# Attention scores on float32r hi/lo operands: split key and query buffers, their producers on ScalarE and VectorE, the score matmuls, and later zero fills on GpSimd

A Trainium2 kernel in raw Bass, reviewed for correctness before it was run.

## The reference

~~~python
import jax, jax.numpy as jnp
from jax import lax
import numpy as np
D_MODEL = 1024
BATCH = 1
SEQ = 512
DEPTH = 1
GRID_W = 64
HEAD_DIM = 64
ATTN_HEADS = 8
ATTN_KV_HEADS = 2
ATTN_GROUP = ATTN_HEADS // ATTN_KV_HEADS
ROPE_THETA = 10000.0
Q_BLOCK = 128
HGRN_HEADS = 8
HGRN_KEY_DIM = 64
HGRN_VAL_DIM = 64
HGRN_CHUNK = 32
ATTN_WIDTH = ATTN_HEADS * HEAD_DIM
KV_WIDTH = ATTN_KV_HEADS * HEAD_DIM
HGRN_KW = HGRN_HEADS * HGRN_KEY_DIM
HGRN_VW = HGRN_HEADS * HGRN_VAL_DIM
D_FF = 2816
NORM_EPS = 1e-6
IN_SPLITS = (ATTN_WIDTH, KV_WIDTH, KV_WIDTH, HGRN_KW, HGRN_KW, HGRN_KW, HGRN_VW, HGRN_VW, D_MODEL, D_MODEL)
IN_WIDTH = 3 * KV_WIDTH + ATTN_WIDTH - KV_WIDTH + 3 * HGRN_KW + 2 * HGRN_VW + 2 * D_MODEL
kernel_name = "hybrid_gqa_axial_hgrn2_macaron"
def rmsnorm(x, g):
    x32 = x.astype(jnp.float32)
    y = x32 * lax.rsqrt(jnp.mean(x32 * x32, axis=-1, keepdims=True) + NORM_EPS)
    return (y * g.astype(jnp.float32)).astype(x.dtype)
def swiglu(h, w_gate, w_up, w_down):
    return (jax.nn.silu(h @ w_gate) * (h @ w_up)) @ w_down
def split_columns(p):
    offsets = [int(o) for o in np.cumsum(IN_SPLITS)[:-1]]
    return jnp.split(p, offsets, axis=-1)
def axial_rope_tables(seq_len):
    rows = seq_len // GRID_W
    row = jnp.repeat(jnp.arange(rows, dtype=jnp.float32), GRID_W)
    col = jnp.tile(jnp.arange(GRID_W, dtype=jnp.float32), rows)
    n_freq = HEAD_DIM // 4
    inv = ROPE_THETA ** (-jnp.arange(n_freq, dtype=jnp.float32) / n_freq)
    ang = jnp.concatenate([row[:, None] * inv, col[:, None] * inv], axis=-1)
    return jnp.cos(ang), jnp.sin(ang)
def apply_rope(x, cos, sin):
    x32 = x.astype(jnp.float32)
    x1, x2 = jnp.split(x32, 2, axis=-1)
    c = cos[:, None, :]
    s = sin[:, None, :]
    return jnp.concatenate([x1 * c - x2 * s, x2 * c + x1 * s], axis=-1).astype(x.dtype)
def axial_gqa_attention(q, k, v, q_g, k_g, cos, sin):
    B, S, _ = q.shape
    q = apply_rope(rmsnorm(q.reshape(B, S, ATTN_HEADS, HEAD_DIM), q_g), cos, sin)
    k = apply_rope(rmsnorm(k.reshape(B, S, ATTN_KV_HEADS, HEAD_DIM), k_g), cos, sin)
    v = v.reshape(B, S, ATTN_KV_HEADS, HEAD_DIM)
    q = (q * (HEAD_DIM ** -0.5)).reshape(B, S // Q_BLOCK, Q_BLOCK, ATTN_KV_HEADS, ATTN_GROUP, HEAD_DIM)
    q_blocks = jnp.moveaxis(q, 1, 0)
    def attend(qb):
        s = jnp.einsum('bqgrd,bkgd->bgrqk', qb, k).astype(jnp.float32)
        p = jax.nn.softmax(s, axis=-1).astype(v.dtype)
        return jnp.einsum('bgrqk,bkgd->bqgrd', p, v)
    o = lax.map(attend, q_blocks)
    return jnp.moveaxis(o, 0, 1).reshape(B, S, ATTN_WIDTH)
def gated_scan_chunked(q, k, v, log_f):
    B, H, S, Dk = q.shape
    Dv = v.shape[-1]
    C = HGRN_CHUNK
    N = S // C
    q, k, v, log_f = [t.astype(jnp.float32).reshape(B, H, N, C, t.shape[-1]) for t in (q, k, v, log_f)]
    b = jnp.cumsum(log_f, axis=3)
    b_mid = b[:, :, :, C // 2 - 1:C // 2, :]
    b_last = b[:, :, :, C - 1:, :]
    scores = jnp.einsum('bhntd,bhnsd->bhnts', q * jnp.exp(b - b_mid), k * jnp.exp(b_mid - b))
    lower = jnp.tril(jnp.ones((C, C), dtype=bool))
    scores = jnp.where(lower, scores, 0.0)
    o_intra = jnp.einsum('bhnts,bhnse->bhnte', scores, v)
    contrib = jnp.einsum('bhnsd,bhnse->bhnde', k * jnp.exp(b_last - b), v)
    decay = jnp.exp(b_last[:, :, :, 0, :])
    def step(state, inp):
        dec, add = inp
        return dec[..., None] * state + add, state
    _, states_in = lax.scan(step, jnp.zeros((B, H, Dk, Dv), jnp.float32),
                            (jnp.moveaxis(decay, 2, 0), jnp.moveaxis(contrib, 2, 0)))
    states_in = jnp.moveaxis(states_in, 0, 2)
    o_inter = jnp.einsum('bhntd,bhnde->bhnte', q * jnp.exp(b), states_in)
    return (o_intra + o_inter).reshape(B, H, S, Dv)
def hgrn2_bidirectional(q, f_fwd, f_bwd, i, g, lb, norm_g):
    B, S, _ = q.shape
    def heads(t, d):
        return t.reshape(B, S, HGRN_HEADS, d).transpose(0, 2, 1, 3)
    qh = heads(jax.nn.silu(q), HGRN_KEY_DIM)
    vh = heads(i, HGRN_VAL_DIM)
    def direction(f_logits, lb_dir, reverse):
        f = lb_dir + (1.0 - lb_dir) * jax.nn.sigmoid(f_logits.astype(jnp.float32))
        kh = heads(1.0 - f, HGRN_KEY_DIM)
        lfh = heads(jnp.log(f), HGRN_KEY_DIM)
        ts = (qh, kh, vh, lfh)
        if reverse:
            ts = tuple(jnp.flip(t, axis=2) for t in ts)
        o = gated_scan_chunked(*ts)
        return jnp.flip(o, axis=2) if reverse else o
    o = direction(f_fwd, lb[0], False) + direction(f_bwd, lb[1], True)
    o = rmsnorm(o.transpose(0, 2, 1, 3), norm_g.reshape(HGRN_HEADS, HGRN_VAL_DIM))
    o = o.reshape(B, S, HGRN_VW) * jax.nn.silu(g.astype(jnp.float32))
    return o.astype(g.dtype)
def setup_inputs(seed: int = 0) -> dict:
    key = jax.random.key(seed)
    ks = jax.random.split(key, 20)
    f32 = jnp.float32
    def w(k, shape, fan_in):
        return jax.random.normal(k, shape, f32) * (fan_in ** -0.5)
    def gain(k, shape):
        return 1.0 + 0.02 * jax.random.normal(k, shape, f32)
    return {
        "x": jax.random.normal(ks[0], (BATCH, SEQ, D_MODEL), f32),
        "ffn1_norm_g": gain(ks[1], (DEPTH, D_MODEL)),
        "ffn1_w_gate": w(ks[2], (DEPTH, D_MODEL, D_FF), D_MODEL),
        "ffn1_w_up": w(ks[3], (DEPTH, D_MODEL, D_FF), D_MODEL),
        "ffn1_w_down": w(ks[4], (DEPTH, D_FF, D_MODEL), D_FF),
        "mix_norm_g": gain(ks[5], (DEPTH, D_MODEL)),
        "w_in": w(ks[6], (DEPTH, D_MODEL, IN_WIDTH), D_MODEL),
        "q_norm_g": gain(ks[7], (DEPTH, HEAD_DIM)),
        "k_norm_g": gain(ks[8], (DEPTH, HEAD_DIM)),
        "hgrn_lb_logits": 0.1 * jax.random.normal(ks[9], (2, DEPTH + 1, HGRN_KW), f32),
        "hgrn_out_norm_g": gain(ks[10], (DEPTH, HGRN_VW)),
        "w_branch_attn": w(ks[11], (DEPTH, ATTN_WIDTH, D_MODEL), ATTN_WIDTH),
        "w_branch_hgrn": w(ks[12], (DEPTH, HGRN_VW, D_MODEL), HGRN_VW),
        "w_out": w(ks[13], (DEPTH, D_MODEL, D_MODEL), D_MODEL),
        "ffn2_norm_g": gain(ks[14], (DEPTH, D_MODEL)),
        "ffn2_w_gate": w(ks[15], (DEPTH, D_MODEL, D_FF), D_MODEL),
        "ffn2_w_up": w(ks[16], (DEPTH, D_MODEL, D_FF), D_MODEL),
        "ffn2_w_down": w(ks[17], (DEPTH, D_FF, D_MODEL), D_FF),
        "final_norm_g": gain(ks[18], (D_MODEL,)),
    }
def reference(x, ffn1_norm_g, ffn1_w_gate, ffn1_w_up, ffn1_w_down, mix_norm_g, w_in,
              q_norm_g, k_norm_g, hgrn_lb_logits, hgrn_out_norm_g, w_branch_attn,
              w_branch_hgrn, w_out, ffn2_norm_g, ffn2_w_gate, ffn2_w_up, ffn2_w_down,
              final_norm_g):
    S = x.shape[1]
    cos, sin = axial_rope_tables(S)
    lb_all = jnp.cumsum(jax.nn.softmax(hgrn_lb_logits.astype(jnp.float32), axis=1), axis=1)
    for l in range(DEPTH):
        x = x + 0.5 * swiglu(rmsnorm(x, ffn1_norm_g[l]), ffn1_w_gate[l], ffn1_w_up[l], ffn1_w_down[l])
        h = rmsnorm(x, mix_norm_g[l])
        aq, ak, av, hq, hff, hfb, hi, hg, ga, gb = split_columns(h @ w_in[l])
        y_attn = axial_gqa_attention(aq, ak, av, q_norm_g[l], k_norm_g[l], cos, sin) @ w_branch_attn[l]
        y_hgrn = hgrn2_bidirectional(hq, hff, hfb, hi, hg, lb_all[:, l, :], hgrn_out_norm_g[l]) @ w_branch_hgrn[l]
        merged = jax.nn.sigmoid(ga) * y_attn + jax.nn.sigmoid(gb) * y_hgrn
        x = x + merged @ w_out[l]
        x = x + 0.5 * swiglu(rmsnorm(x, ffn2_norm_g[l]), ffn2_w_gate[l], ffn2_w_up[l], ffn2_w_down[l])
    return rmsnorm(x, final_norm_g)
_drawn_inputs = setup_inputs
def setup_inputs(seed=0):
    import zlib
    import numpy as np
    out = dict(_drawn_inputs(seed))
    spreads = {}
    factors = {'ffn1_norm_g': 5.869,
     'mix_norm_g': 5.759,
     'q_norm_g': 8.0,
     'k_norm_g': 8.0,
     'hgrn_lb_logits': 8.0,
     'hgrn_out_norm_g': 8.0,
     'ffn2_norm_g': 7.548,
     'final_norm_g': 2.91}
    for name, (base, spread) in spreads.items():
        noise = np.random.default_rng([zlib.crc32(name.encode()), seed]).standard_normal(out[name].shape)
        drawn = base * np.exp(spread * noise) if base else spread * noise
        out[name] = __import__('jax').numpy.asarray(drawn.astype(out[name].dtype))
    for name, factor in factors.items():
        out[name] = (out[name] * factor).astype(out[name].dtype)
    return out
~~~

## The kernel before

This version passed the check below.

Parts that the change does not touch are left out, as marked.

~~~python
from contextlib import ExitStack
import numpy as np
import concourse.bass as bass
from concourse import mybir
F32 = mybir.dt.float32
F32R = mybir.dt.float32r
I32 = mybir.dt.int32
U32 = mybir.dt.uint32
ALU = mybir.AluOpType
ACT = mybir.ActivationFunctionType
AX = mybir.AxisListType
P = 128
D, S, FF = 1024, 512, 2816
HD = 64
NH, NKV = 8, 2
HH = 8
CHUNK = 32
SUPER = 2 * CHUNK
NSUP = S // SUPER
EPS = 1e-6
ROOT_D = D ** -0.5
KT = D // P
FT = FF // P
ST = S // P
UW = KT * P
DW = FT // 2 * P
RAW_SLOTS, W_SLOTS, AHEAD = 2, 4, 3
PAIRS = HH // 2
LINE = 256
STREAMS = [("up1", 2 * FT, UW), ("down1", 2 * KT, DW), ("proj", 26, UW), ("gates", 2 * KT, UW),
           ("branch", KT, UW),
           ("wout", KT, UW), ("up2", 2 * FT, UW), ("down2", FT, UW)]
BASE, WIDTH = {}, []
for _name, _count, _width in STREAMS:
    BASE[_name] = len(WIDTH)
    WIDTH += [_width] * _count
UNITS = len(WIDTH)
PROJ = ([("av", 0), ("ak", 0)] + [("aq", t) for t in range(4)] + [("hi", t) for t in range(4)]
        + [("hf", h) for h in range(4)] + [("hq", t) for t in range(4)]
        + [("hf", h) for h in range(4, HH)] + [("hg", t) for t in range(4)])
V_TILES = {i: w for w, i in enumerate(i for i, (kind, _) in enumerate(PROJ) if kind in ("av", "hi"))}
FIRST_ITEM = 9
GATES_ATTN, GATES_SILU, GATES_TILE = [0, 1], [2, 3, 4], [[5], [6], [7], [8], [9], [10, 11], [12], [13]]
GATE_PLACES = ([("x", n) for n in range(6)] + [("hq", 0), ("spare", 0), ("hgate", 0), ("hq", 1), ("hq", 2), ("hgate", 1),
               ("k_in0", 0), ("hq", 3), ("hgate", 2), ("k_in1", 0)])
GATES_LAST = [14, 15]
TILES = 2 * PAIRS
SCRATCH = 2048
ITEMS = 4 * ST
MIX_CONSTS = [("cos", S), ("sin", S), ("keep", S), ("mask", 2 * P), ("head_mean", P)]
MIX_COLS = sum(w for _, w in MIX_CONSTS)
def build(nc, xT_in, up1, down1, proj, gates, branch, wout, up2, down2, mix_const, small_const, gains, gain_row, lb_logits, x_spill, out):
    with ExitStack() as ctx:
        def sb(name, shape, dt=F32):
            return ctx.enter_context(nc.sbuf_tensor(name, shape, dt))
        def sem(name):
            return ctx.enter_context(nc.semaphore(name))
        small = sb("small", [P, 2 * P])
# ... lines 59 to 79 left out
        REGION = 110 * 1024
# ... lines 81 to 97 left out
        hq, hgate = at("hq", 32, [P, 4, S]), at("hgate", 40, [P, 4, S])
        v_h = at("v_h", 48, [P, ST, S])
        consts = at("consts", 56, [P, MIX_COLS])
        c = {}
        col = 0
        for name, width in MIX_CONSTS:
            c[name] = consts[:, col:col + width]
            col += width
        qk = at("qk", 64, [P, 5, S])
        v_a = at("v_a", 74, [P, ST, P])
        prob = at("prob", 76, [P, 2, S])
        prob_t = at("prob_t", 80, [P, 2, ST, P])
        q_cos = prob
        q_swap = [at("q_swap0", 16, [P, S]), at("q_swap1", 18, [P, S])]
        v_tmp = at("v_tmp", 85, [P, S])
        q_sq, q_ms, q_rs, q_t = (at(n, 87 + 2 * i, [P, S]) for i, n in enumerate(("q_sq", "q_ms", "q_rs", "q_t")))
        silu_tmp = [q_sq, q_ms, q_rs, q_t]
        k_in = [at("k_in0", 64, [P, S]), sq_sum]
        b_cum = [at("b_cum0", 66, [P, S]), at("b_cum1", 68, [P, S])]
        q_pad = [at("q_pad0", 78, [P, 7, S])[:, 0:7:6, :], xT[:, 6:8, :]]
        k_sc = [at("k_sc0", 70, [P, S]), at("k_sc1", 72, [P, S])]
        q_sc, k_end = at("q_sc", 74, [P, S]), at("k_end", 76, [P, S])
        k_nat = [at("k_nat0", 80, [P, ST, P]), at("k_nat1", 88, [P, ST, P])]
        kq_far = at("kq_far", 82, [P, NSUP, 2, CHUNK])
        state = [at("state0", 84, [P, HD, NSUP]), at("state1", 86, [P, HD, NSUP])]
        sc_m = [at("sc_m0", 96, [P, 2, S]), at("sc_m1", 100, [P, 2, S])]
        decay = [at("decay0", 104, [P, S])[:], at("decay1", 106, [P, S])[:]]
        spare = at("spare", 108, [P, 1, S])
        o_ms, o_rs = at("o_ms", 92, [P, S]), at("o_rs", 94, [P, S])
        o_t = at("o_t", 56, [P, S])
        o_u = at("o_u", 58, [P, S])
# ... lines 129 to 132 left out
        ps = ctx.enter_context(nc.psum_tensor("ps", [P, 8, S], F32))
        UP_BANKS, RES_BANKS, MEAN_BANK, Y_BANKS = (0, 2), 4, 6, (6, 7)
        XT_BANKS, TOK_BANKS = (4, 5, 7), (4, 0)
        raw_loaded = [sem(f"raw_loaded{i}") for i in range(RAW_SLOTS)]
        x_loaded = [sem(f"x_loaded{n}") for n in range(KT)]
        const_loaded, small_loaded, mix_loaded = sem("const_loaded"), sem("small_loaded"), sem("mix_loaded")
        hi_done, lo_done, unit_done = sem("hi_done"), sem("lo_done"), sem("unit_done")
        x_done, sq_done, sum_done = sem("x_done"), sem("sq_done"), sem("sum_done")
        hh_done, h_done, mean_done = sem("hh_done"), sem("h_done"), sem("mean_done")
        rv_done, rln_done, ry_done, rs_done = sem("rv_done"), sem("rln_done"), sem("ry_done"), sem("rs_done")
        gate_read, up_read, sig_done = sem("gate_read"), sem("up_read"), sem("sig_done")
        prod_done, act_done, ghi_done, glo_done = sem("prod_done"), sem("act_done"), sem("ghi_done"), sem("glo_done")
        dve_seq, act_seq, pool_seq = sem("dve_seq"), sem("act_seq"), sem("pool_seq")
        lb_loaded, lb_exp, lb_ready = sem("lb_loaded"), sem("lb_exp"), sem("lb_ready")
        proj_read = sem("proj_read")
        vt_done, vn_done = sem("vt_done"), sem("vn_done")
        qsq_done, qms_done, qeps_done, qr_done = sem("qsq_done"), sem("qms_done"), sem("qeps_done"), sem("qr_done")
        cos_done = sem("cos_done")
        qn_done, rope_done = sem("qn_done"), sem("rope_done")
        qswap_done = [sem(f"qswap_done{i}") for i in range(2)]
        s_done, nm_done, p_done, pt_done = sem("s_done"), sem("nm_done"), sem("p_done"), sem("pt_done")
        pta_done, ptb_done, pv_done = sem("pta_done"), sem("ptb_done"), sem("pv_done")
        inv_done, pn_done, yahi_done, yalo_done = sem("inv_done"), sem("pn_done"), sem("yahi_done"), sem("yalo_done")
        fs_done, sl_done, sil_done = sem("fs_done"), sem("sl_done"), sem("sil_done")
        k_done, lf_done, b_done = sem("k_done"), sem("lf_done"), sem("b_done")
        d1_done, d3_done = sem("d1_done"), sem("d3_done")
        fd_done, fac_done, kfar_done, qfar_done = sem("fd_done"), sem("fac_done"), sem("kfar_done"), sem("qfar_done")
        e5_done = sem("e5_done")
        e1_done, e2_done, e3_done, e4_done = sem("e1_done"), sem("e2_done"), sem("e3_done"), sem("e4_done")
        qs_done, ks_done, ke_done, qe_done = sem("qs_done"), sem("ks_done"), sem("ke_done"), sem("qe_done")
        sc_done, scm_done, kt_done, kn_done = sem("sc_done"), sem("scm_done"), sem("kt_done"), sem("kn_done")
        zero_done, con_done, state_done = sem("zero_done"), sem("con_done"), sem("state_done")
        o_done, osq_done, oms_done = sem("o_done"), sem("osq_done"), sem("oms_done")
        ocp_done, pad_zeroed = sem("ocp_done"), sem("pad_zeroed")
# ... lines 167 to 177 left out
        FIRST_UNITS, PARTS, PART, WARM, WARM_BANK = 2, 4, UW // 4, 11, 7
        PART_BEHIND = [1, 3, 4]
        RAW_CREDIT, W_CREDIT, BANK_CREDIT = RAW_SLOTS, W_SLOTS, 2
# ... lines 181 to 184 left out
        def _(sp):
# ... lines 186 to 206 left out
            for name, count, width in STREAMS:
                if name == "proj":
                    for i in range(count):
                        if 8 <= i <= 12:
                            m = i - 8
                            sp.wait_ge(qn_done, m + 1)
                            if m >= 2:
                                sp.wait_ge(rope_done, m - 1)
                            for at_row in range(0, P, 32):
                                sp.dma_start(q_swap[m % 2][at_row:at_row + 32, :],
                                             qk[at_row ^ 32:(at_row ^ 32) + 32, m, :]).then_inc(qswap_done[m % 2], 16)
                        sp.wait_ge(lo_done, BASE[name] + i + 1)
                        sp.dma_start(raw[:, i % 2, 0:width], proj[i, :, :]).then_inc(raw_loaded[i % 2], 16)
# ... lines 220 to 230 left out
                sp.dma_start(out[t, :, S:D], x_tok[:, t, S:D]).then_inc(out_stored, 16)
            sp.wait_ge(out_stored, 16 * 2 * ST)
        @block.gpsimd
        def _(pool):
            nc.gpsimd.memset(g_lo[:, 0, :].bitcast(F32), 0.0).then_inc(warm_ready, 1)
            def accumulate(first, a):
                pool.wait_ge(sq_done, a + 1)
                if first:
                    nc.gpsimd.tensor_copy(sq_sum[:], sq[:]).then_inc(sum_done, 1)
                else:
                    pool.wait_ge(sum_done, a)
                    nc.gpsimd.tensor_tensor(sq_sum[:], sq_sum[:], sq[:], ALU.add).then_inc(sum_done, 1)
            pool.wait_ge(mean_done, 1)
            for n in range(KT):
                accumulate(n == 0, 8 + n)
            for d in range(2):
                nc.gpsimd.memset(decay[d], 0.0).then_inc(zero_done, 1)
            for masked in sc_m:
                nc.gpsimd.memset(masked[:], 0.0).then_inc(zero_done, 1)
            pool.wait_ge(mix_loaded, 16)
            for m in range(5):
                pool.wait_ge(qn_done, m + 1)
                if m >= 2:
                    pool.wait_ge(rope_done, m - 1)
                nc.gpsimd.tensor_tensor(q_cos[:, m % 2, :], qk[:, m, :], c["cos"], ALU.mult).then_inc(cos_done, 1)
            supers = lambda t: t.rearrange("p (n c) -> p n c", c=SUPER)
            def to_end(u):
                pool.wait_ge(b_done, u + 1)
                b3 = supers(b_cum[u % 2][:])
                if u >= 2:
                    pool.wait_ge(kfar_done, u - 1)
                upper, lower = (b3[:, :, 16:33:16], b3[:, :, 32:49:16]) if u % 2 else (b3[:, :, 31:48:16], b3[:, :, 15:32:16])
                nc.gpsimd.tensor_tensor(fac[:, u % 2, :, :], upper, lower, ALU.subtract).then_inc(fd_done, 1)
                if u == 0:
                    pool.wait_ge(pt_done, 2 * ITEMS)
                else:
                    pool.wait_ge(kt_done, u)
                end = b3[:, :, 0 if u % 2 else SUPER - 1]
                nc.gpsimd.tensor_tensor(supers(k_end[:]), end.unsqueeze(2).to_broadcast([P, NSUP, SUPER]), b3,
                                        ALU.subtract).then_inc(d3_done, 1)
            def query(u):
                pool.wait_ge(e1_done, u + 1)
                pool.wait_ge(sil_done, u // 2 + 1)
                nc.gpsimd.tensor_tensor(q_sc[:], q_sc[:], hq[:, u // 2, :], ALU.mult).then_inc(qs_done, 1)
                pool.wait_ge(qs_done, u + 1)
                pool.wait_ge(fac_done, u + 1)
                late = 1 - u % 2
                nc.gpsimd.tensor_tensor(kq_far[:, :, late, :], supers(q_sc[:])[:, :, CHUNK * late:CHUNK * (late + 1)],
                                        fac[:, u % 2, :, late].unsqueeze(2).to_broadcast([P, NSUP, CHUNK]), ALU.mult).then_inc(qfar_done, 1)
            def key_to_end(u):
                pool.wait_ge(e3_done, u + 1)
                pool.wait_ge(k_done, u + 1)
                nc.gpsimd.tensor_tensor(k_end[:], k_end[:], k_in[u % 2][:], ALU.mult).then_inc(ke_done, 1)
            def gate_outputs(t):
                pool.wait_ge(osq_done, t + 1)
                pool.wait_ge(sil_done, HH)
                nc.gpsimd.tensor_tensor(o_t[:], o_t[:], hgate[:, t, :], ALU.mult).then_inc(og_done, 1)
            pool.wait_ge(spilled, 16)
            nc.gpsimd.memset(q_pad[1], 0.0).then_inc(pad_zeroed, 1)
            pool.wait_ge(sil_done, HH)
            pool.wait_ge(pt_done, 2 * ITEMS)
            nc.gpsimd.memset(q_pad[0], 0.0).then_inc(pad_zeroed, 1)
            to_end(0)
            query(0)
            key_to_end(0)
            pool.wait_ge(sil_done, HH)
            pool.wait_ge(pv_done, ITEMS)
            for masked in k_nat:
                nc.gpsimd.memset(masked[:], 0.0).then_inc(zero_done, 1)
            to_end(1)
            for u in range(TILES - 1):
# ... lines 302 to 307 left out
            gate_outputs(PAIRS - 1)
            pool.wait_ge(mean_done, 2)
            for n in range(KT):
                accumulate(n == 0, 16 + n)
            pool.wait_ge(grow_loaded, 16)
            for t in range(ST):
                pool.wait_ge(tsq_done, t + 1)
                nc.gpsimd.tensor_tensor(x_tok[:, t, 0:S], x_tok[:, t, 0:S], out_gain[:, 0:S], ALU.mult).then_inc(tgain_done, 1)
        @block.scalar
        def _(act):
            A = nc.scalar.activation
# ... lines 319 to 326 left out
            def split_hi(cst, it=0, width=None):
# ... lines 328 to 332 left out
                act.wait_ge(unit_done, cst + 1 + 4 * it)
                A(w_hi[:, cst % 4, 0:width], raw[:, cst % 2, 0:width], ACT.Copy).then_inc(hi_done, 1)
            def x_tile(r, it, q, split):
                n = 2 * it + q
# ... lines 337 to 343 left out
            def x_to_tokens(groups):
                for g in groups:
                    act.wait_ge(xt_done, g + 1)
                    A(x_tok[:, g // 2, S * (g % 2):S * (g % 2 + 1)], ps[:, XT_BANKS[g % 3], :], ACT.Copy).then_inc(xtok_done, 1)
            def down_tokens():
                base = BASE["down2"]
# ... lines 350 to 357 left out
                for t in range(ST):
# ... lines 359 to 368 left out
                    act.wait_ge(tgain_done, t + 1)
                    A(x_tok[:, t, 0:S], x_tok[:, t, 0:S], ACT.Copy, scale=tok_y[:, t:t + 1]).then_inc(out_act, 1)
                act.wait_ge(out_act, ST)
                act.dma_start(out[ST - 1, :, 0:S], x_tok[:, ST - 1, 0:S]).then_inc(out_stored, 16)
            def rms_estimate(m):
                act.wait_ge(mean_done, m + 1)
                A(sq[:], ps[:, MEAN_BANK, :], ACT.Copy, scale=1.0 / D, bias=EPS).then_inc(rv_done, 1)
                act.wait_ge(rv_done, m + 1)
                A(rs[:], sq[:], ACT.Ln).then_inc(rln_done, 1)
                act.wait_ge(rln_done, m + 1)
                A(rs[:], rs[:], ACT.Exp, scale=-0.5).then_inc(ry_done, 1)
            def ffn(k):
                base, f0 = BASE[f"up{k}"], FT * (k - 1)
                def up_body(it, first=False, groups=()):
                    for q in range(2):
                        if q:
# ... lines 385 to 393 left out
                        act.wait_ge(act_done, f + 1)
                        A(g_hi[:, 2 * it + q, :], un[:], ACT.Copy).then_inc(ghi_done, 1)
                if k == 1:
                    up_body(0, True)
# ... lines 398 to 420 left out
            def first_parts(h):
                part = slice(PART * h, PART * (h + 1))
                for i in range(FIRST_UNITS):
                    act.wait_ge(raw_loaded[i] if h == PARTS - 1 else part_loaded[h][i], 16)
                    A(w_hi[:, i, part], raw[:, i, part], ACT.Copy).then_inc(first_hi, 1)
            first_parts(0)
            act.wait_ge(const_loaded, 16)
            for n in range(KT):
                act.wait_ge(x_loaded[n], 16)
                A(h_hi[:, n, :], xT[:, n, :], ACT.Copy, scale=gain[:, n:n + 1]).then_inc(hh_done, 1)
                if n in PART_BEHIND:
                    first_parts(PART_BEHIND.index(n) + 1)
            for n in range(KT):
                if n >= 3:
                    act.wait_ge(sum_done, n - 1)
                A((sq, un)[n % 2][:] if n else sq_sum[:], xT[:, n, :], ACT.Square).then_inc(sq_done, 1)
                if n == 2:
                    split_hi(2)
            ffn(1)
            def prob_t_copy(q):
                act.wait_ge(pt_done, 2 * q + 1)
                if q:
                    act.wait_ge(pv_done, q)
                A(prob_t[:, 0, :, :].rearrange("p a b -> p (a b)"), ps[:, 4, :], ACT.Copy).then_inc(pta_done, 1)
            def exp_scores(q):
                for a in range(2):
                    act.wait_ge(nm_done, 2 * q + 1 + a)
                    if q:
                        act.wait_ge(pt_done, 2 * q - 1 + a)
                    A(prob[:, a, :], ps[:, 2 + a, :], ACT.Exp, bias=neg_max[:, q, a:a + 1],
                      accum_out=prob_sum[:, q, a:a + 1]).then_inc(p_done, 1)
            def normalize_probs(q):
                act.wait_ge(inv_done, q + 1)
                for a in range(2):
                    A(prob[:, a, :], prob[:, a, :], ACT.Copy, scale=inv_sum[:, q, a:a + 1]).then_inc(pn_done, 1)
            def y_hi(t):
                act.wait_ge(pv_done, 4 * t + 4)
                A(ya_hi[:, t, :], ps[:, Y_BANKS[t % 2], :], ACT.Copy).then_inc(yahi_done, 1)
            def sigmoids():
                act.wait_ge(proj_read, len(PROJ) + BANK_CREDIT)
# ... lines 461 to 470 left out
            base = BASE["proj"]
            for i, (kind, t) in enumerate(PROJ):
                if i == 2:
                    act.wait_ge(lb_ready, 1)
                    A(lbt[:], lbt[:], ACT.Exp).then_inc(lb_exp, 1)
                if 3 <= i <= 7:
                    m = i - 3
                    act.wait_ge(qms_done, m + 1)
                    if m:
                        act.wait_ge(qn_done, m)
                    A(q_ms[:], ps[:, 4, :], ACT.Copy, bias=EPS).then_inc(qeps_done, 1)
                    act.wait_ge(qeps_done, m + 1)
                    A(q_rs[:], q_ms[:], ACT.Ln).then_inc(act_seq, 1)
                    act.wait_ge(act_seq, m + 1)
                    A(q_rs[:], q_rs[:], ACT.Exp, scale=-0.5).then_inc(qr_done, 1)
                if 0 <= i - FIRST_ITEM - 1 < ITEMS:
                    normalize_probs(i - FIRST_ITEM - 1)
                for n in {0: (0, 1), 1: ()}.get(i, (i,)):
                    split_hi(base + n + AHEAD)
                if i == 0:
                    rms_estimate(1)
                if kind in ("ak", "aq"):
                    m = i - 1
                    act.wait_ge(proj_read, i + 1 + BANK_CREDIT)
                    if m:
                        act.wait_ge(qms_done, m)
                    A(q_sq[:], qk[:, m, :], ACT.Square).then_inc(qsq_done, 1)
                w = V_TILES.get(i - 1)
                if w is not None:
                    act.wait_ge(vt_done, w + 1)
                    vt = ps[:, 7, :].rearrange("p (a b) -> p a b", b=P)
                    A(v_a[:] if w == 0 else v_h[:, :, P * (w - 1):P * w], vt, ACT.Copy).then_inc(vn_done, 1)
                q = i - FIRST_ITEM
                if q >= 6 and q % 4 == 2:
# ... lines 505 to 510 left out
            def log_f(u):
# ... lines 512 to 514 left out
                else:
                    act.wait_ge(s_done, 2 * ITEMS)
                act.wait_ge(fs_done, u + 1)
                A(k_in[u % 2][:], forget[:, u, :], ACT.Identity, bias=one_minus_lb[:, u:u + 1],
                  scale=lb_minus_one[:, u:u + 1]).then_inc(k_done, 1)
                A(forget[:, u, :], forget[:, u, :], ACT.Ln, bias=lb[:, u:u + 1], scale=one_minus_lb[:, u:u + 1]).then_inc(lf_done, 1)
            def exponentials(u):
                act.wait_ge(d1_done, u + 1)
                if u == 0:
                    act.wait_ge(pv_done, ITEMS)
                    act.wait_ge(zero_done, 4)
                if u:
                    act.wait_ge(sc_done, u)
# ... lines 528 to 539 left out
                A(decay[u % 2].rearrange("p (e n) -> p e n", n=NSUP)[:, :, n],
                  ends.unsqueeze(1).to_broadcast([P, HD, NSUP - 1]), ACT.Exp).then_inc(e5_done, 1)
                act.wait_ge(e5_done, u + 1)
                A(b[:], b[:], ACT.Exp).then_inc(e4_done, 1)
            def norm_exp(t):
                act.wait_ge(oms_done, t + 1)
                A(o_ms[:], ps[:, 6, :], ACT.Copy, bias=EPS).then_inc(oeps_done, 1)
                act.wait_ge(oeps_done, t + 1)
                A(o_rs[:], o_ms[:], ACT.Ln).then_inc(act_seq, 1)
# ... lines 549 to 552 left out
            def yb_hi(t):
                act.wait_ge(on_done, t + 1)
                A(yb[:, 2 * t, :], o_u[:], ACT.Copy).then_inc(ybhi_done, 1)
            def keys_to_sbuf(u):
                act.wait_ge(kt_done, u + 1)
                if u:
                    act.wait_ge(con_done, u)
                else:
                    act.wait_ge(zero_done, 6)
                for b, tokens in enumerate(head_rows):
                    A(k_nat[b][tokens, :, :].rearrange("p j c -> p (j c)"), ps[tokens, 6, :], ACT.Copy).then_inc(kn_done, 1)
            def outputs_to_sbuf(t):
                act.wait_ge(o_done, 2 * t + 2)
                if t:
                    act.wait_ge(on_done, t)
                for a, rows in enumerate(head_rows):
                    out = o_t[rows, :].rearrange("p (j b c) -> p j b c", b=2, c=P)
                    for b, from_rows in enumerate(head_rows):
                        A(out[:, :, b, :], ps[from_rows, 7, 2 * P * a:2 * P * (a + 1)].rearrange("p (j c) -> p j c", c=P),
                          ACT.Copy).then_inc(ocp_done, 1)
                act.wait_ge(ocp_done, 4 * t + 4)
                A(o_ms[:], o_t[:], ACT.Square).then_inc(osq_done, 1)
# ... lines 575 to 631 left out
        def _(dve):
            V = nc.vector
# ... lines 634 to 660 left out
            def h_tile(r, it, q):
                n = 2 * it + q
                dve.wait_ge(hh_done, 8 * r + n + 1)
                stt(h_lo[:, n, :], xT[:, n, :], gain[:, bass.ds(8 * r + n, 1)], h_hi[:, n, :].bitcast(F32),
                    ALU.mult, ALU.subtract).then_inc(h_done, 1)
            def residual(r, it, q, done, factor):
                n = 2 * it + q
# ... lines 668 to 701 left out
            def ffn(k):
                base, f0 = BASE[f"up{k}"], FT * (k - 1)
                def up_body(it, first=False):
                    for q in range(2):
                        f = f0 + 2 * it + q
# ... lines 707 to 722 left out
                        dve.wait_ge(ghi_done, f + 1)
                        tt(g_lo[:, 2 * it + q, :], un[:], g_hi[:, 2 * it + q, :].bitcast(F32), ALU.subtract).then_inc(glo_done, 1)
                        dve.wait_ge(glo_done, f + 1)
                up_body(0, True)
# ... lines 727 to 745 left out
            def first_parts(h):
                part = slice(PART * h, PART * (h + 1))
                for i in range(FIRST_UNITS):
                    dve.wait_ge(first_hi, FIRST_UNITS * h + i + 1)
                    tt(w_lo[:, i, part], raw[:, i, part], w_hi[:, i, part].bitcast(F32), ALU.subtract).then_inc(first_lo, 1)
            def first_sum(n):
                dve.wait_ge(sq_done, n + 1)
                dve.wait_ge(sum_done, n)
                tt(sq_sum[:], sq_sum[:], (sq, un)[n % 2][:], ALU.add).then_inc(sum_done, 1)
            first_parts(0)
            for n in range(KT):
                h_tile(0, 0, n)
                if n in PART_BEHIND:
                    first_parts(PART_BEHIND.index(n) + 1)
            dve.wait_ge(sq_done, 1)
            dve.sem_inc(sum_done, 1)
            first_sum(1)
            split_lo(2)
            for n in range(2, KT):
                first_sum(n)
            ffn(1)
            def y_lo(t):
                dve.wait_ge(yahi_done, t + 1)
                tt(ya_lo[:, t, :], ps[:, Y_BANKS[t % 2], :], ya_hi[:, t, :].bitcast(F32), ALU.subtract).then_inc(yalo_done, 1)
            def inverse_sums(q):
                dve.wait_ge(p_done, 2 * q + 2)
                V.reciprocal(inv_sum[:, q, :], prob_sum[:, q, :]).then_inc(inv_done, 1)
            def attention_step(q):
                if 0 <= q - 1 < ITEMS:
                    dve.wait_ge(pt_done, 2 * q)
                    V.tensor_copy(prob_t[:, 1, :, :].rearrange("p a b -> p (a b)"), ps[:, 5, :]).then_inc(ptb_done, 1)
                if 0 <= q < ITEMS:
                    for a in range(2):
                        dve.wait_ge(s_done, 2 * q + 1 + a)
                        V.reduce_max(neg_max[:, q, a:a + 1], ps[:, 2 + a, :], AX.X, negate=True).then_inc(nm_done, 1)
            def lower_bound():
                dve.wait_ge(lb_loaded, 16)
                link(tt(lb[:], lbl[:, 0, :], lbl[:, 1, :], ALU.max))
                tt(lbt[:, 0, :], lbl[:, 0, :], lb[:], ALU.subtract)
                tt(lbt[:, 1, :], lbl[:, 1, :], lb[:], ALU.subtract).then_inc(lb_ready, 1)
                V.tensor_scalar(gq8[:], gain[:, 32:33], HD ** -0.5, None, ALU.mult)
                dve.wait_ge(lb_exp, 1)
# ... lines 788 to 800 left out
            for i, (kind, t) in enumerate(PROJ):
# ... lines 802 to 819 left out
                w = V_TILES.get(i)
                if w:
                    dve.wait_ge(vt_done, w)
                dst = {"av": v_tmp[:], "hi": v_tmp[:], "ak": qk[:, 0, :], "aq": qk[:, min(1 + t, 4), :], "hf": forget[:, t, :],
                       "hq": hq[:, t % 4, :], "hg": hgate[:, t % 4, :]}[kind]
                dve.wait_ge(unit_done, base + i + 1 + W_CREDIT)
                tt(dst, ps[:, i % 2, :], rs[:], ALU.mult).then_inc(proj_read, 1)
                if 4 <= i <= 8:
                    m = i - 4
                    dve.wait_ge(mix_loaded, 16)
                    dve.wait_ge(qswap_done[m % 2], 64 * (m // 2 + 1))
                    link(tt(q_t[:], q_swap[m % 2][:], c["sin"], ALU.mult))
                    dve.wait_ge(cos_done, m + 1)
                    tt(qk[:, m, :], q_cos[:, m % 2, :], q_t[:], ALU.add).then_inc(rope_done, 1)
                    dve.wait_ge(rope_done, m + 1)
                attention_step(i - FIRST_ITEM)
            gate_base = BASE["gates"]
            def gate_lo(g):
                split_lo(gate_base + g + AHEAD)
            def gate_evac(g):
                if g == 0:
                    dve.wait_ge(spilled, 16)
                dve.wait_ge(unit_done, gate_base + g + 1 + W_CREDIT)
                tt(gate_at[g], ps[:, g % 2, :], rs[:], ALU.mult).then_inc(proj_read, 1)
            chunks = lambda t: t.rearrange("p (n c) -> p n c", c=CHUNK)
            supers = lambda t: t.rearrange("p (n c) -> p n c", c=SUPER)
            def cumulate(u):
                b, turn = b_cum[u % 2], slice(None, None, -1 if u % 2 else 1)
                dve.wait_ge(lf_done, u + 1)
                V.tensor_tensor_scan(b[:, turn], c["keep"], forget[:, u, turn], 0.0, ALU.mult, ALU.add).then_inc(b_done, 1)
                dve.wait_ge(b_done, u + 1)
                b3 = chunks(b[:])
                mid = b3[:, :, CHUNK // 2 if u % 2 else CHUNK // 2 - 1]
                tt(chunks(k_sc[u % 2][:]), b3, mid.unsqueeze(2).to_broadcast([P, 2 * NSUP, CHUNK]), ALU.subtract).then_inc(d1_done, 1)
            def normalize(t):
                dve.wait_ge(oy_done, t + 1)
# ... lines 856 to 860 left out
            def yb_lo(t):
                dve.wait_ge(ybhi_done, t + 1)
                tt(yb[:, 2 * t + 1, :], o_u[:], yb[:, 2 * t, :].bitcast(F32), ALU.subtract).then_inc(yblo_done, 1)
                dve.wait_ge(yblo_done, t + 1)
            def query_key(u):
# ... lines 866 to 873 left out
            def query_from_edge(u):
# ... lines 875 to 879 left out
                for a, rows in enumerate(head_rows):
                    tt(q_pad[u % 2][rows, a, :], b_cum[u % 2][rows, :], hq[rows, u // 2, :], ALU.mult).then_inc(qe_done, 1)
            def mask_scores(u):
                dve.wait_ge(sc_done, u + 1)
# ... lines 884 to 889 left out
            def scan_states(u):
# ... lines 891 to 895 left out
                con, flat = ps[:, 4 + u % 2, :], state[u % 2][:].rearrange("p e n -> p (e n)")
                V.tensor_tensor_scan(flat[:, turn], decay[u % 2][:, turn], con[:, turn], 0.0, ALU.mult, ALU.add).then_inc(state_done, 1)
            g0, g1 = GATES_ATTN
            dve.wait_ge(s_done, 2 * ITEMS)
            gate_evac(g0)
            for j in range(HH):
# ... lines 902 to 916 left out
            gate_evac(g4)
            dve.wait_ge(zero_done, 4)
            for u in range(TILES):
                t, odd = u // 2, u % 2
# ... lines 921 to 967 left out
        def _(pe):
            T = nc.tensor
# ... lines 970 to 983 left out
            def mean(m):
                pe.wait_ge(sum_done, 8 * m + 8)
                if m == 0:
                    pe.wait_ge(small_loaded, 16)
                T.matmul(ps[:, MEAN_BANK, :], ones, sq_sum[:], start=True, stop=True).then_inc(mean_done, 1)
            def x_transposes(g):
                t, half = g // 2, g % 2
# ... lines 991 to 994 left out
                ins.then_inc(xt_done, 1)
            def token_products(t, half, slot, kp, last=False):
                rows = slice(P * t, P * (t + 1))
                for i in range(2):
# ... lines 999 to 1044 left out
            def ffn(k):
                base, f0, m = BASE[f"up{k}"], FT * (k - 1), 2 * (k - 1)
                def up_body(it, first=False, groups={}):
                    for q in range(2):
                        if first and k == 1 and q == 0:
# ... lines 1050 to 1069 left out
                base = BASE["down1"]
                def down_body(it, first=False):
                    for q in range(2):
                        pe.wait_ge(x_done, 2 * it + q + 1)
                        for w in range(2):
                            cst = base + 2 * q + w
                            pe.wait_ge(lo_done, cst + 4 * it + 1 + RAW_CREDIT)
                            wait = (lambda j: pe.wait_ge(glo_done, f0 + FT // 2 * w + j + 1)) if first and q == 0 else None
                            product(RES_BANKS + q, cst % 4, FT // 2, lambda j: g_hi[:, FT // 2 * w + j, :],
                                    lambda j: g_lo[:, FT // 2 * w + j, :], wait, start=w == 0, stop=w == 1).then_inc(unit_done, 1)
                down_body(0, True)
                with pe.Fori(1, KT // 2) as it:
                    down_body(it)
            pe.wait_ge(warm_ready, 1)
            for _ in range(WARM):
                T.matmul(ps[:, WARM_BANK, :], g_lo[:, 0, 0:P], g_lo[:, 0, :], start=True, stop=True)
            ffn(1)
            base = BASE["proj"]
            def scores(q):
                t, qt = q // 4, q % 4
                if q == 0:
                    pe.wait_ge(rope_done, 5)
                for a in range(2):
                    if q:
                        pe.wait_ge(p_done, 2 * q - 1 + a)
                    rows = slice(HD * a, HD * (a + 1))
                    T.matmul(ps[:, 2 + a, :], qk[rows, 1 + t, P * qt:P * (qt + 1)], qk[rows, 0, :],
                             start=True, stop=True).then_inc(s_done, 1)
            def prob_transposes(q):
                for a, ev in ((0, pta_done), (1, ptb_done)):
                    pe.wait_ge(pn_done, 2 * q + 1 + a)
                    if q:
                        pe.wait_ge(ev, q)
                    for j in range(ST):
                        ins = T.transpose(ps[:, 4 + a, P * j:P * (j + 1)], prob[:, a, P * j:P * (j + 1)], ident)
                    ins.then_inc(pt_done, 1)
            def weighted(q):
                t, qt = q // 4, q % 4
                if q == 0:
                    pe.wait_ge(vn_done, 1)
                if q == 4:
                    pe.wait_ge(vn_done, 5)
                if t >= 2 and qt == 0:
# ... lines 1113 to 1128 left out
            for i, (kind, t) in enumerate(PROJ):
# ... lines 1130 to 1145 left out
                if 2 <= i <= 6:
                    m = i - 2
                    pe.wait_ge(qsq_done, m + 1)
                    if m:
                        pe.wait_ge(qeps_done, m)
                    T.matmul(ps[:, 4, :], c["head_mean"], q_sq[:], start=True, stop=True).then_inc(qms_done, 1)
                items(i - FIRST_ITEM)
            def gate_unit(g):
# ... lines 1154 to 1162 left out
            def gate_second_half(g):
                cst = BASE["gates"] + g
                product(g % 2, cst % 4, KT // 2, lambda j: h_hi[:, KT // 2 + j, :], lambda j: h_lo[:, KT // 2 + j, :],
                        start=False, off=KT // 2).then_inc(unit_done, 1)
            for q, g in zip(range(len(PROJ) - FIRST_ITEM, ITEMS + 3), GATES_ATTN):
                gate_unit(g)
# ... lines 1169 to 1171 left out
            def mean_square(t):
                pe.wait_ge(osq_done, t + 1)
                pe.wait_ge(kn_done, 2 * min(2 * t + 3, TILES))
                T.matmul(ps[:, 6, :], c["head_mean"], o_ms[:], start=True, stop=True).then_inc(oms_done, 1)
            def key_transposes(u):
                pe.wait_ge(ke_done, u + 1)
# ... lines 1178 to 1278 left out
def kernel(**inputs):
# ... lines 1280 to 1344 left out
    args = [nc.dram_tensor(f"{k}_dram", v.shape, F32, kind="ExternalInput").ap() for k, v in arrays.items()]
    out = nc.dram_tensor("out_dram", (ST, P, D), F32, kind="ExternalOutput").ap()
    x_spill = nc.dram_tensor("x_spill_dram", (P, KT, S), F32, kind="Internal").ap()
# ... lines 1348 to 1351 left out
~~~

## The change

The score matmuls ran on full fp32 operands. The change splits the roped keys and queries into a float32r high part and a float32r remainder, as the weights already are. For each head, one 128-row matmul forms q_hi·k_hi + q_lo·k_hi, because the low query sits in the other head's rows and the high key is stored twice. A 64-row matmul then adds q_hi·k_low. The new buffers borrow the space of `sc_m`, `decay` and `spare`, so the zero fills of `decay` and `sc_m` move behind the last score.

~~~diff
--- before.py
+++ after.py
@@ -39,8 +39,10 @@
         + [("hf", h) for h in range(4)] + [("hq", t) for t in range(4)]
         + [("hf", h) for h in range(4, HH)] + [("hg", t) for t in range(4)])
 V_TILES = {i: w for w, i in enumerate(i for i, (kind, _) in enumerate(PROJ) if kind in ("av", "hi"))}
 FIRST_ITEM = 9
+LOW_AT = [FIRST_ITEM + 1, FIRST_ITEM + 5, FIRST_ITEM + 9]
+QUERY_AT = [6, 7, FIRST_ITEM + 4, FIRST_ITEM + 8]
 GATES_ATTN, GATES_SILU, GATES_TILE = [0, 1], [2, 3, 4], [[5], [6], [7], [8], [9], [10, 11], [12], [13]]
 GATE_PLACES = ([("x", n) for n in range(6)] + [("hq", 0), ("spare", 0), ("hgate", 0), ("hq", 1), ("hq", 2), ("hgate", 1),
                ("k_in0", 0), ("hq", 3), ("hgate", 2), ("k_in1", 0)])
 GATES_LAST = [14, 15]
@@ -109,8 +111,10 @@
         prob_t = at("prob_t", 80, [P, 2, ST, P])
         q_cos = prob
         q_swap = [at("q_swap0", 16, [P, S]), at("q_swap1", 18, [P, S])]
         v_tmp = at("v_tmp", 85, [P, S])
+        k_twice, k_low = at("k_twice", 95, [P, 2, S], F32R), at("k_low", 107, [P, S], F32R)
+        q_parts = [at("q_parts0", 99, [P, 2, S], F32R), at("q_parts1", 103, [P, 2, S], F32R)]
         q_sq, q_ms, q_rs, q_t = (at(n, 87 + 2 * i, [P, S]) for i, n in enumerate(("q_sq", "q_ms", "q_rs", "q_t")))
         silu_tmp = [q_sq, q_ms, q_rs, q_t]
         k_in = [at("k_in0", 64, [P, S]), sq_sum]
         b_cum = [at("b_cum0", 66, [P, S]), at("b_cum1", 68, [P, S])]
@@ -147,8 +151,9 @@
         proj_read = sem("proj_read")
         vt_done, vn_done = sem("vt_done"), sem("vn_done")
         qsq_done, qms_done, qeps_done, qr_done = sem("qsq_done"), sem("qms_done"), sem("qeps_done"), sem("qr_done")
         cos_done = sem("cos_done")
+        khi_done, klo_done, qhi_done, qlo_done = sem("khi_done"), sem("klo_done"), sem("qhi_done"), sem("qlo_done")
         qn_done, rope_done = sem("qn_done"), sem("rope_done")
         qswap_done = [sem(f"qswap_done{i}") for i in range(2)]
         s_done, nm_done, p_done, pt_done = sem("s_done"), sem("nm_done"), sem("p_done"), sem("pt_done")
         pta_done, ptb_done, pv_done = sem("pta_done"), sem("ptb_done"), sem("pv_done")
@@ -242,18 +247,19 @@
                     nc.gpsimd.tensor_tensor(sq_sum[:], sq_sum[:], sq[:], ALU.add).then_inc(sum_done, 1)
             pool.wait_ge(mean_done, 1)
             for n in range(KT):
                 accumulate(n == 0, 8 + n)
-            for d in range(2):
-                nc.gpsimd.memset(decay[d], 0.0).then_inc(zero_done, 1)
-            for masked in sc_m:
-                nc.gpsimd.memset(masked[:], 0.0).then_inc(zero_done, 1)
             pool.wait_ge(mix_loaded, 16)
             for m in range(5):
                 pool.wait_ge(qn_done, m + 1)
                 if m >= 2:
                     pool.wait_ge(rope_done, m - 1)
                 nc.gpsimd.tensor_tensor(q_cos[:, m % 2, :], qk[:, m, :], c["cos"], ALU.mult).then_inc(cos_done, 1)
+            pool.wait_ge(s_done, 2 * ITEMS)
+            for d in range(2):
+                nc.gpsimd.memset(decay[d], 0.0).then_inc(zero_done, 1)
+            for masked in sc_m:
+                nc.gpsimd.memset(masked[:], 0.0).then_inc(zero_done, 1)
             supers = lambda t: t.rearrange("p (n c) -> p n c", c=SUPER)
             def to_end(u):
                 pool.wait_ge(b_done, u + 1)
                 b3 = supers(b_cum[u % 2][:])
@@ -441,8 +447,19 @@
                 act.wait_ge(pt_done, 2 * q + 1)
                 if q:
                     act.wait_ge(pv_done, q)
                 A(prob_t[:, 0, :, :].rearrange("p a b -> p (a b)"), ps[:, 4, :], ACT.Copy).then_inc(pta_done, 1)
+            def keys_twice():
+                act.wait_ge(rope_done, 1)
+                for a, rows in enumerate(head_rows):
+                    for copy in head_rows:
+                        A(k_twice[copy, a, :], qk[rows, 0, :], ACT.Copy).then_inc(khi_done, 1)
+            def query_hi(t):
+                act.wait_ge(rope_done, t + 2)
+                if t >= 2:
+                    act.wait_ge(s_done, 8 * (t - 1))
+                for a, rows in enumerate(head_rows):
+                    A(q_parts[t % 2][rows, a, :], qk[rows, 1 + t, :], ACT.Copy).then_inc(qhi_done, 1)
             def exp_scores(q):
                 for a in range(2):
                     act.wait_ge(nm_done, 2 * q + 1 + a)
                     if q:
@@ -482,8 +499,12 @@
                     act.wait_ge(qeps_done, m + 1)
                     A(q_rs[:], q_ms[:], ACT.Ln).then_inc(act_seq, 1)
                     act.wait_ge(act_seq, m + 1)
                     A(q_rs[:], q_rs[:], ACT.Exp, scale=-0.5).then_inc(qr_done, 1)
+                if i == 5:
+                    keys_twice()
+                if i in QUERY_AT:
+                    query_hi(QUERY_AT.index(i))
                 if 0 <= i - FIRST_ITEM - 1 < ITEMS:
                     normalize_probs(i - FIRST_ITEM - 1)
                 for n in {0: (0, 1), 1: ()}.get(i, (i,)):
                     split_hi(base + n + AHEAD)
@@ -766,8 +787,17 @@
             ffn(1)
             def y_lo(t):
                 dve.wait_ge(yahi_done, t + 1)
                 tt(ya_lo[:, t, :], ps[:, Y_BANKS[t % 2], :], ya_hi[:, t, :].bitcast(F32), ALU.subtract).then_inc(yalo_done, 1)
+            def keys_low():
+                dve.wait_ge(khi_done, 4)
+                for a, rows in enumerate(head_rows):
+                    tt(k_low[rows, :], qk[rows, 0, :], k_twice[rows, a, :].bitcast(F32), ALU.subtract).then_inc(klo_done, 1)
+            def query_low(t):
+                dve.wait_ge(qhi_done, 2 * t + 2)
+                for a, rows in enumerate(head_rows):
+                    tt(q_parts[t % 2][head_rows[1 - a], a, :], qk[rows, 1 + t, :], q_parts[t % 2][rows, a, :].bitcast(F32),
+                       ALU.subtract).then_inc(qlo_done, 1)
             def inverse_sums(q):
                 dve.wait_ge(p_done, 2 * q + 2)
                 V.reciprocal(inv_sum[:, q, :], prob_sum[:, q, :]).then_inc(inv_done, 1)
             def attention_step(q):
@@ -831,9 +861,14 @@
                     link(tt(q_t[:], q_swap[m % 2][:], c["sin"], ALU.mult))
                     dve.wait_ge(cos_done, m + 1)
                     tt(qk[:, m, :], q_cos[:, m % 2, :], q_t[:], ALU.add).then_inc(rope_done, 1)
                     dve.wait_ge(rope_done, m + 1)
+                if i == 8:
+                    keys_low()
+                    query_low(0)
                 attention_step(i - FIRST_ITEM)
+                if i in LOW_AT:
+                    query_low(1 + LOW_AT.index(i))
             gate_base = BASE["gates"]
             def gate_lo(g):
                 split_lo(gate_base + g + AHEAD)
             def gate_evac(g):
@@ -1087,15 +1122,18 @@
             base = BASE["proj"]
             def scores(q):
                 t, qt = q // 4, q % 4
                 if q == 0:
-                    pe.wait_ge(rope_done, 5)
+                    pe.wait_ge(klo_done, 2)
+                if qt == 0:
+                    pe.wait_ge(qlo_done, 2 * t + 2)
+                cols = slice(P * qt, P * (qt + 1))
                 for a in range(2):
                     if q:
                         pe.wait_ge(p_done, 2 * q - 1 + a)
-                    rows = slice(HD * a, HD * (a + 1))
-                    T.matmul(ps[:, 2 + a, :], qk[rows, 1 + t, P * qt:P * (qt + 1)], qk[rows, 0, :],
-                             start=True, stop=True).then_inc(s_done, 1)
+                    T.matmul(ps[:, 2 + a, :], q_parts[t % 2][:, a, cols], k_twice[:, a, :], start=True, stop=False)
+                for a, rows in enumerate(head_rows):
+                    T.matmul(ps[:, 2 + a, :], q_parts[t % 2][rows, a, cols], k_low[rows, :], start=False, stop=True).then_inc(s_done, 1)
             def prob_transposes(q):
                 for a, ev in ((0, pta_done), (1, ptb_done)):
                     pe.wait_ge(pn_done, 2 * q + 1 + a)
                     if q:
~~~

## The check

The check is the build for the chip, then a run in the instruction-level simulator with its race detector on. The run must end, and the outputs must be finite and agree with the reference within bounds. The ways it can end:

A. it passes
B. a data race: two accesses to the same memory (SBUF, PSUM or DRAM) that nothing orders, a PSUM bank conflict among them
C. a semaphore race: a wait that different increments can meet, or an increment or clear that is not ordered with a wait and can change what the wait sees
D. deadlock or hang: instructions wait on each other for ever, whether the build finds the cycle, the simulator stops, or the run times out
E. NaN or inf turns up in an output or on the way
F. wrong values: finite, but they differ from the reference by more than the check allows
G. a read of memory that was never written or still holds another tile's data, or an access out of bounds
H. the build refuses the kernel: no space, an operand or instruction that the hardware rules do not allow, or a check of the builder such as low-precision accumulation
I. the chip stops the program with an error

## The review, before the run

**Space.** `k_twice` takes 95–99 KiB, `q_parts` 99–103 and 103–107, and `k_low` 107–109, inside the 110 KiB region.
- `q_t` ends at 95, so `q_sq`, `q_ms`, `q_rs` and `q_t` do not touch them.
- Among the later tenants are `o_rs` (94–96), `sc_m` (96–104), `decay` (104–108) and `spare` (108–110).
- The old version zeroed 96–108 before the projections and needed the zeros to last, so nothing else lived there during attention.
- Only 95–96 and 108–109 rest on allocations that are not shown.

**Handing the space on.** GpSimd now runs `pool.wait_ge(s_done, 2 * ITEMS)` before the four memsets. The 32nd increment sits on the last `k_low` matmul, and matmuls finish in order, so every reader is done. The writers precede it through `klo_done` and `qlo_done`. DVE waits for the same 32 before its first gate, so `spare` is safe. The users of `decay` and `sc_m` still wait for `zero_done` 4. GpSimd has no other duty between the rope products and that point, so the delay blocks nobody.

**Contents.** For head a, `q_parts[..][rows, a]` holds q_hi and `head_rows[1 - a]` holds q_lo. `k_twice[:, a]` holds k_hi of head a in both halves. The sum is (q_hi + q_lo)·k_hi + q_hi·k_low, with a lo·lo term of second order. All 128 rows and all 512 columns are written before use. Gains of 8 make the softmax sharp, but the same split already carries the projections.

**Counts.**
- `khi_done` reaches 4 and the wait is 4. `klo_done` reaches 2 and the wait is 2.
- `qhi_done` and `qlo_done` gain 2 per tile, and the waits are `2 * t + 2`.
- `query_hi(t)` needs `rope_done` t+2, because the queries are slots 1 to 4.
- Slot 0 is refilled at t=2 after `s_done` 8 (items 0–3), and slot 1 at t=3 after 16 (items 4–7). Both are exact. The low halves follow through `qhi_done`.

**Order and deadlock.**
- ACT at i=5 waits for `rope_done` 1, set by DVE at i=4. That needs high unit 7, which ACT wrote at i=4.
- ACT at i=6 needs DVE i=5, hence high unit 8, which ACT writes at i=5. ACT at i=7 needs DVE i=6, hence unit 9, which ACT writes at i=6.
- DVE at i=8 needs ACT i=5 and i=6.
- ACT at i=13 waits for `s_done` 8, which `exp_scores(3)` should already have implied at i=12.
- DVE produces tiles 1, 2 and 3 at i=10, 14 and 18. PE wants them at 13, 17 and 21.
- No cycle appears. DVE's low-split schedule is partly hidden and is assumed to run `AHEAD` = 3 units ahead.

**PSUM.** Banks 2 and 3 each get `start=True, stop=False`, then `start=False, stop=True`. The first waits for `p_done` of the previous item in that bank. `s_done` moved to the closing matmul, so `reduce_max` cannot see a partial sum. The two 64-row matmuls use different banks, as before.

**Reuse of `qk`.** PE no longer reads it. ACT and DVE do, and both finish before the last `qlo_done`, hence before `s_done` 32, which gates `k_in[0]`. `b_cum` and `k_sc` are first written by DVE, behind its own wait for `s_done` 32.

**Operand rules.**
- Both SBUF inputs of `query_low` start in the same rows; only the output moves by 64. The Trainium skill, page "VectorE: DVE Perf Modes", restricts inputs that start in different quadrants, which is not the case here.
- ACT already moves rows across halves in `outputs_to_sbuf`.
- Every matmul operand is written as F32R and subtracted through `.bitcast(F32)`, the existing pattern.
- A float32r matmul on rows 64–127 has no visible precedent, but the fp32 one used the same rows. The output covers 128 partitions from 0.
- `head_rows` is used on ACT and DVE already, so it is most likely a build-level name.

The least trusted places are that 64-row float32r matmul and the two unseen 1 KiB strips.

A 76, B 7, C 1, D 5, E 1, F 3, G 2, H 4, I 1.

Forecast: A

## The result

The version passed the check. It also gave the right result on a Trainium2 chip.

## An earlier try

An earlier version of this change read memory that it had not written, or went out of bounds:

~~~text
RuntimeError: Attempt to read data for sbuf tensor q_parts0_73 (id: 58) accessed memory that's partially uninitialized
~~~

From that version to this one:

~~~diff
--- before.py
+++ after.py
@@ -34,18 +34,19 @@
 for _name, _count, _width in STREAMS:
     BASE[_name] = len(WIDTH)
     WIDTH += [_width] * _count
 UNITS = len(WIDTH)
 PROJ = ([("av", 0), ("ak", 0)] + [("aq", t) for t in range(4)] + [("hi", t) for t in range(4)]
         + [("hf", h) for h in range(4)] + [("hq", t) for t in range(4)]
         + [("hf", h) for h in range(4, HH)] + [("hg", t) for t in range(4)])
 V_TILES = {i: w for w, i in enumerate(i for i, (kind, _) in enumerate(PROJ) if kind in ("av", "hi"))}
 FIRST_ITEM = 9
+LOW_AT = [FIRST_ITEM + 1, FIRST_ITEM + 5, FIRST_ITEM + 9]
 QUERY_AT = [6, 7, FIRST_ITEM + 4, FIRST_ITEM + 8]
 GATES_ATTN, GATES_SILU, GATES_TILE = [0, 1], [2, 3, 4], [[5], [6], [7], [8], [9], [10, 11], [12], [13]]
 GATE_PLACES = ([("x", n) for n in range(6)] + [("hq", 0), ("spare", 0), ("hgate", 0), ("hq", 1), ("hq", 2), ("hgate", 1),
                ("k_in0", 0), ("hq", 3), ("hgate", 2), ("k_in1", 0)])
 GATES_LAST = [14, 15]
 TILES = 2 * PAIRS
 SCRATCH = 2048
 ITEMS = 4 * ST
 MIX_CONSTS = [("cos", S), ("sin", S), ("keep", S), ("mask", 2 * P), ("head_mean", P)]
@@ -858,21 +859,21 @@
                     dve.wait_ge(mix_loaded, 16)
                     dve.wait_ge(qswap_done[m % 2], 64 * (m // 2 + 1))
                     link(tt(q_t[:], q_swap[m % 2][:], c["sin"], ALU.mult))
                     dve.wait_ge(cos_done, m + 1)
                     tt(qk[:, m, :], q_cos[:, m % 2, :], q_t[:], ALU.add).then_inc(rope_done, 1)
                     dve.wait_ge(rope_done, m + 1)
                 if i == 8:
                     keys_low()
                     query_low(0)
-                if i in QUERY_AT[1:]:
-                    query_low(QUERY_AT.index(i))
                 attention_step(i - FIRST_ITEM)
+                if i in LOW_AT:
+                    query_low(1 + LOW_AT.index(i))
             gate_base = BASE["gates"]
             def gate_lo(g):
                 split_lo(gate_base + g + AHEAD)
             def gate_evac(g):
                 if g == 0:
                     dve.wait_ge(spilled, 16)
                 dve.wait_ge(unit_done, gate_base + g + 1 + W_CREDIT)
                 tt(gate_at[g], ps[:, g % 2, :], rs[:], ALU.mult).then_inc(proj_read, 1)
             chunks = lambda t: t.rearrange("p (n c) -> p n c", c=CHUNK)
~~~

## Which parts matter

Each of these was run through the same check:

- the change without its part at lines 246 to 256 (from `for d in range(2):`) of the kernel before: read memory that it had not written, or went out of bounds ("RuntimeError: Attempt to read data for sbuf tensor decay0_94 (id: 79) accessed memory that's potentially conflicting with /   - q_parts1_74 (line 90, ")
- the change without its part at lines 445 to 486 (from `def exp_scores(q):`) of the kernel before: deadlocked ("DeadlockException: Deadlock detected! / simulate(): machine quiescent with 21 timeline(s) still parked — deadlock: /   core 0 I-233: parked on SemWait { wait: SyncWait { sync_type: semaphore, id: 114, ant_name: Some("lo_done"), wait_mode: sem_ge_imm, wait_value: Some(75), wait_reg: None }, receive_overhead_ns: 0 }")
- the change without its part at lines 1091 to 1097 (from `pe.wait_ge(rope_done, 5)`) of the kernel before: passed the check

## Why

**The order of the low halves is what the earlier try got wrong.** PE's `pe.wait_ge(qlo_done, 2 * t + 2)` only counts increments; it does not say which tile made them. In this version DVE runs `query_low(0)` at i == 8, then `LOW_AT` = [10, 14, 18] gives tiles 1, 2 and 3. The value 2 therefore means tile 0, 4 means tile 1, and so on.

The earlier try used `if i in QUERY_AT[1:]`, which is [7, 13, 17]. `query_low(1)` then ran at i=7, one trip before tile 0, and took `qlo_done` to 2. At i=8 `keys_low()` took `klo_done` to 2. PE's first score could then pass both waits before `query_low(0)` had written. It read the low rows of `q_parts[0]`, and the tool named `q_parts0`, "partially uninitialized". The fix also moved the call behind `attention_step`. Whether the new trip alone would have been enough was not run.

**The borrowed space needs the late zero fills.** `q_parts1` covers 103–107 KiB and `decay0` 104–106. With the memsets left before the rope loop, the run failed on a `decay0` read, with `q_parts1` as the conflict. `exponentials` writes only `NSUP - 1` of each `NSUP` entries of `decay`, so the remaining entry depends on the memset.

Here the memsets follow `pool.wait_ge(s_done, 2 * ITEMS)`. The 32nd `s_done` comes from the last closing score matmul, so every reader of the four split buffers has finished, and so have their writers. The readers of `decay` and `sc_m` still wait for `zero_done`. Keeping the memsets late but without that wait was not run.

**The ACT producers must exist, and must come early enough.** Without them the run deadlocked. In code order, DVE at i == 8 enters `keys_low` and waits at `dve.wait_ge(khi_done, 4)`, which nothing raises. The printed wait is `lo_done` 75. With `BASE["proj"]` = 60, SP's `sp.wait_ge(lo_done, BASE[name] + i + 1)` asks for 75 at i=14. If DVE splits one unit per trip, `AHEAD` = 3 units on, and `RAW_CREDIT` counts for 2, it stops with `lo_done` at 74. The lines that would confirm that count are left out, and the message does not name the engine.

In the whole version, the new waits of DVE at i=8 (`khi_done` 4 and `qhi_done` 2) are met by ACT's i=5 and i=6, whose rope waits are met by DVE's i=4 and i=5.

**Refilling the two query slots.** `query_hi(2)` waits for `s_done` 8, which is items 0 to 3, the last readers of slot 0. `query_hi(3)` waits for 16, the last readers of slot 1. The low half follows through `qhi_done`. ACT's own order already implies both: `exp_scores(3)` and `exp_scores(7)`, which wait through `nm_done` on the same scores, must come before `normalize_probs(3)` at i=13 and `normalize_probs(7)` at i=17, and no call of `exp_scores` stands between `query_hi` and `normalize_probs`. Leaving these waits out was not run.

**The sum.** For each head the 128-row matmul gives (q_hi + q_lo)·k_hi, and the 64-row matmul adds q_hi·k_low. Each head has its own bank, opened with `start=True`, and `s_done` sits on the closing matmul, so `reduce_max` sees a whole sum.

**What the evidence does not settle.** Putting the old fp32 score matmuls back also passed. The check therefore does not need the split scores; they are an alternative route that stays within bounds. The margin to the bounds is not shown, and neither is any time gained. Dropping the `k_low` term was not run.

## On a chip

A simulator pass leaves open whether the chip multiplies float32r operands with the same rounding, and whether the 64-row float32r matmul starting at row 64 behaves the same; nothing shown states either rule for that case. The Trainium skill, page "TensorE: Matmul & The Clock Gate", allows operands to start at partition 64. The reported right result on a Trainium2 chip closes the question for this version and its inputs.

## The review in hindsight

The forecast was right. Two steps decided it. One placed the new buffers in KiB and tied the moved memsets to `s_done` 32, and the run without that part confirms that the move is needed (the wait alone was not tested). The other walked ACT, DVE and PE trip by trip, with "DVE produces tiles 1, 2 and 3 at i=10, 14 and 18. PE wants them at 13, 17 and 21".

One real gap remains. Under "Counts" the review says that `qhi_done` and `qlo_done` "gain 2 per tile, and the waits are `2 * t + 2`", as if matching totals were enough. The wait is only meaningful if the tiles are produced in rising order. The trip numbers it listed show that they are (8, 10, 14, 18), but the review did not draw that conclusion. That was exactly the point on which the earlier try failed, with the same totals.

The trust ranking was also off: the 64-row float32r matmul and the two 1 KiB strips gave no trouble, while the schedule of `query_low` was the delicate part.

## What to carry to other kernels

When one counting semaphore serves several tiles, check that the increments come in the order the waits assume, not only that the totals match: in the earlier try tile 1's increments met tile 0's wait. When new buffers borrow space that was zeroed early, check that the zero fill waits for the borrower's last read and write and that the users of the zeros still wait for the fill, because a later partial write may still rely on those zeros. When producers are placed in a software-pipelined loop, list for each engine the trip that makes a value and the trip that needs it.
